# A change to a kernel

A Trainium2 kernel in Tile. Each change is traced through the code before it is run; then its result is given, and at the end why.

## The inputs

From the reference program:

~~~python
D_MODEL = 1024
BATCH = 1
SEQ = 512
DEPTH = 1
CHUNK = 64
Q_BLOCK = 128
GDN_HEADS = 4
GDN_HEAD_DIM = 128
GDN_WIDTH = GDN_HEADS * GDN_HEAD_DIM
GDN_CONV = 4
SB_HEADS = 8
SB_HEAD_DIM = 64
SB_WIDTH = SB_HEADS * SB_HEAD_DIM
SC_GROUPS = 8
SC_WIDTH = 512
SC_CONV = 3
N_BRANCH = 3
BRANCH_WIDTH = 512
D_FF = 4 * D_MODEL
EPS = 1e-6
_SIZES = (3 * GDN_WIDTH,
          GDN_WIDTH,
          GDN_HEADS,
          GDN_HEADS,
          3 * SB_WIDTH,
          SC_WIDTH,
          SC_WIDTH,
          SC_WIDTH,
          N_BRANCH * D_MODEL)
IN_PROJ_WIDTH = sum(_SIZES)
SPLIT_POINTS = tuple(int(s) for s in np.cumsum(_SIZES)[:-1])
kernel_name = "hybrid_gdn_stickbreak_shortconv_block"
_drawn_inputs = setup_inputs
def setup_inputs(seed: int = 0) -> dict:
    key = jax.random.key(seed)
    ks = jax.random.split(key, 16)
    f32 = jnp.float32
    def normal(k, shape, scale):
        return jax.random.normal(k, shape, f32) * scale
    def gain(k):
        return 1.0 + 0.02 * jax.random.normal(k, (DEPTH, D_MODEL), f32)
    dt = jnp.exp(jax.random.uniform(ks[5], (DEPTH, GDN_HEADS), f32, np.log(1e-3), np.log(1e-1)))
    return {
        "x": jax.random.normal(ks[0], (BATCH, SEQ, D_MODEL), f32),
        "norm_mix_pre": gain(ks[1]),
        "w_in": normal(ks[2], (DEPTH, D_MODEL, IN_PROJ_WIDTH), D_MODEL ** -0.5),
        "conv_qkv_w": normal(ks[3], (DEPTH, GDN_CONV, 3 * GDN_WIDTH), GDN_CONV ** -0.5),
        "gdn_a_log": jnp.log(jax.random.uniform(ks[4], (DEPTH, GDN_HEADS), f32, 1.0, 16.0)),
        "gdn_dt_bias": dt + jnp.log(-jnp.expm1(-dt)),
        "gdn_norm_w": 1.0 + 0.02 * jax.random.normal(ks[6], (DEPTH, GDN_HEAD_DIM), f32),
        "conv_sc_w": normal(ks[7], (DEPTH, SC_CONV, SC_WIDTH), SC_CONV ** -0.5),
        "w_branch": normal(ks[8], (DEPTH, N_BRANCH, BRANCH_WIDTH, D_MODEL), BRANCH_WIDTH ** -0.5),
        "w_out": normal(ks[9], (DEPTH, D_MODEL, D_MODEL), D_MODEL ** -0.5),
        "norm_mix_post": gain(ks[10]),
        "norm_ffn_pre": gain(ks[11]),
        "w_ff1": normal(ks[12], (DEPTH, D_MODEL, D_FF), D_MODEL ** -0.5),
        "w_ff2": normal(ks[13], (DEPTH, D_FF, D_MODEL), D_FF ** -0.5),
        "norm_ffn_post": gain(ks[14]),
    }
def setup_inputs(seed=0):
    import zlib
    import numpy as np
    out = dict(_drawn_inputs(seed))
    spreads = {}
    factors = {'gdn_norm_w': 21.737,
     'norm_mix_post': 10.551,
     'norm_ffn_pre': 37.306,
     'norm_ffn_post': 60.357}
    for name, (base, spread) in spreads.items():
        noise = np.random.default_rng([zlib.crc32(name.encode()), seed]).standard_normal(out[name].shape)
        drawn = base * np.exp(spread * noise) if base else spread * noise
        out[name] = __import__('jax').numpy.asarray(drawn.astype(out[name].dtype))
    for name, factor in factors.items():
        out[name] = (out[name] * factor).astype(out[name].dtype)
    return out
~~~

## The kernel

This version passes the check below. Parts that the changes do not touch are left out, as marked.

~~~python
from contextlib import ExitStack
import numpy as np
import concourse.bass as bass
import concourse.tile as tile
from concourse import mybir
from concourse._compat import with_exitstack
F32 = mybir.dt.float32
F32R = mybir.dt.float32r
AF = mybir.ActivationFunctionType
ALU = mybir.AluOpType
P = 128
D = 1024
KT = D // P
T = 512
NB = T // P
EPS = 1e-6
GH = 4
OFF = -1e4
CI_ID, CI_U, CI_V, CI_ONE, CI_NTRI, CI_I2, CI_X0 = 0, 128, 256, 384, 512, 640, 648
CW = 648 + 256
NU = 164
YD = {
# ... lines 23 to 41 left out
SBY = (7, 10)
NX = 2
PFM = 2
WN = 6
IY = (2, 8, 4)
HY = (3, 3, 1)
CY = (4, 1)
DY = (3, 3)
MY = (1,)
GY = (1, 1, 4, 2, 1, 1, 1)
XT = ((), (), (0,), (1, 2), (3, 4), (5, 6), (7,), ())
VW_NM, VW_CQ, VW_CS, VW_NF, VW_GN = 0, 8, 56, 68, 76
VW = 77
@with_exitstack
def trunk_kernel(ctx, tc, keys, xT, xtok, wst, wab, cst, vec, alog, dtb, wpost, wffn, wfpost, out):
    nc = tc.nc
    rf = lambda ap: ap.bitcast(F32)
    cp = ctx.enter_context(tc.tile_pool(name="cp", bufs=1))
    wp = ctx.enter_context(tc.tile_pool(name="wp", bufs=1))
    hp = ctx.enter_context(tc.tile_pool(name="hp", bufs=2))
    gp = ctx.enter_context(tc.tile_pool(name="gp", bufs=64))
    pp = ctx.enter_context(tc.tile_pool(name="pp", bufs=1, space=bass.MemoryType.PSUM))
    dp = ctx.enter_context(tc.tile_pool(name="dp", bufs=1, space=bass.MemoryType.DRAM))
    cnt = [0]
    def nm(s):
        cnt[0] += 1
        return f"{s}_{cnt[0]}"
    def g2(s, dt=F32, shape=(P, 512)):
        return gp.tile(list(shape), dt, tag="g2", name=nm(s))
    def bank(s="c"):
        return pp.tile([P, 512], F32, tag="c", bufs=5, name=nm(s))
    def mbank():
        return pp.tile([P, 512], F32, tag="mm", bufs=3, name=nm("mm"))
    def dep(later, earlier):
        tc.add_manual_dep(
            later.ins,
            earlier.ins.name,
            mybir.DependencyInfo(mybir.DependencyClass.NoSync, mybir.DependencyReason.DATA),
            reason="order of activation tables",
        )
    phase = [None, []]
    def act_phase(name):
        g = nc.scalar.preload_act_table_set(name)
        for e in phase[1]:
            dep(g, e)
        phase[0], phase[1] = g, []
    def act(*a, **k):
        x = nc.scalar.activation(*a, **k)
        dep(x, phase[0])
        phase[1].append(x)
        return x
    wprio = [100]
    class early:
        def __enter__(self):
            self.keep = tc.cur_priority
            tc.cur_priority = wprio[0]
        def __exit__(self, *a):
            wprio[0] = max(wprio[0] + 8, tc.cur_priority)
            tc.cur_priority = self.keep
    uprio = [50000]
    class urgent:
        def __enter__(self):
            self.keep = tc.cur_priority
            tc.cur_priority = uprio[0]
        def __exit__(self, *a):
            uprio[0] = max(uprio[0] + 8, tc.cur_priority)
            tc.cur_priority = self.keep
    startq = []
    lastw = [None]
    def wload(src, n=1024):
        with early():
            raw = wp.tile([P, n], F32, tag="raw", bufs=2, name=nm("raw"), padded_shape=[P, 1024])
            hl = wp.tile([P, 2, n], F32R, tag="hl", bufs=3, name=nm("hl"), padded_shape=[P, 2, 1024])
            x = lastw[0] = nc.sync.dma_start(raw, src)
            if startq:
                dep(x, startq[-1])
            nc.scalar.copy(hl[:, 0, :], raw)
            nc.vector.tensor_tensor(hl[:, 1, :], raw, rf(hl[:, 0, :]), ALU.subtract)
        return hl
    def wsrc(n, *key):
        if key not in keys:
            keys.append(key)
        return wst[keys.index(key)][:, :n]
    def sums(which, n):
        return [dp.tile([P, 1024], F32, tag=f"{which}{n}{u}", bufs=1, name=f"{which}{n}{u}") for u in range(8)]
    jobs = []
    def plan(t, of, plus):
        jobs.extend((t[u], of[u] if isinstance(of, list) else of(u), plus(u)) for u in range(8))
    def f1(k, n):
        return lambda u: ("ff1", k, n, u)
    def f2(k, n):
        return lambda u: ("ff2", n, 8 * k + u)
# ... lines 134 to 141 left out
    plan(S1, S5, f2(0, 0))
    quiet = [False]
    calls = [0]
    added = []
    LAG = 2
    def presum():
        if quiet[0]:
            return
        while added and (len(added) > LAG or not jobs):
            t, key = added.pop(0)
            nc.gpsimd.dma_start(t, wsrc(1024, *key), accum_op=ALU.add, max_dma_last_dim=4096)
        if jobs:
            t, of, plus = jobs.pop(0)
            with early():
                dep(nc.sync.dma_start(t, wsrc(1024, *of) if isinstance(of, tuple) else of), lastw[0])
            added.append((t, plus))
    def wnext(*key):
        return wload(wsrc(1024, *key))
    def mm(o, l, r, start=True, stop=True, more=False):
        return nc.tensor.matmul(o, l, r, start=start, stop=stop, skip_group_check=more)
    def mm3(o, whi, wlo, xhi, xlo, first, last):
        mm(o, whi, xhi, first, False)
        mm(o, whi, xlo, False, False)
        mm(o, wlo, xhi, False, last)
    def split(hi, lo, src):
        nc.scalar.copy(hi, src)
        nc.vector.tensor_tensor(lo, src, rf(hi), ALU.subtract)
    lanes = []
    class Lane:
        def __init__(self, width):
            self.width = width
            self.todo = []
            self.live = []
            lanes.append(self)
        def add(self, name, gen):
            self.todo.append((name, gen))
        def tick(self):
            while self.todo and len(self.live) < self.width:
                self.live.append([*self.todo.pop(0), 0, 0])
            for t in list(self.live):
                t[2] -= 1
                if t[2] > 0:
                    continue
                try:
                    t[2] = next(t[1]) + YD.get(t[0], {}).get(t[3], 0)
                    t[3] += 1
                except StopIteration:
                    self.live.remove(t)
        def busy(self):
            return bool(self.todo or self.live)
    def tick():
        for l in lanes:
            l.tick()
    def finish():
        while any(l.busy() for l in lanes):
            tick()
    tc.cur_priority = 100000
    act_phase("natural_log_exp_and_others")
    cs = cp.tile([P, 648], F32, name="cs")
    ident = cs[:, CI_ID:CI_ID + 128]
    U = cs[:, CI_U:CI_U + 128]
    ones = cs[:, CI_ONE:CI_ONE + 128]
    cr = cp.tile([P, 128], F32R, name="cr")
    vc = cp.tile([P, VW], F32, name="vc")
    half = cp.tile([P, 2], F32, name="half")
    nc.gpsimd.memset(half[:, 0:1], -0.5)
    nc.gpsimd.memset(half[:, 1:2], 0.5)
    p1 = ctx.enter_context(ExitStack())
    sm = p1.enter_context(tc.tile_pool(name="sm", bufs=1))
    wz, wr = g2("wz"), g2("wr", F32R)
    nc.vector.memset(wz, 0.0)
    nc.vector.tensor_copy(wr, wz)
    pw = bank("warm")
    for _ in range(WN):
        mm(pw, wr[:, 0:128], wr)
    xk = [g2("xk") for _ in range(KT)]
    xh, xl = ([g2(n, F32R) for _ in range(KT)] for n in ("xh", "xl"))
    wv, xt = {}, {}
    ss = cp.tile([P, NB, 2], F32, name="ss")
    with early():
        nc.scalar.dma_start(vc, vec)
    for k in range(KT):
        with early():
            nm_ = vc[:, VW_NM + k:VW_NM + k + 1]
            nc.sync.dma_start(xk[k], xT[:, k, :])
            raw = g2("raw")
            startq.append(nc.sync.dma_start(raw, wsrc(512, "v", k, 1)))
            if k % 2 == 0:
                w = wp.tile([P, 2, 1024], F32R, tag="hl", bufs=3, name=nm("hl"))
            wv[k] = w[:, :, k % 2 * 512:k % 2 * 512 + 512]
            nc.scalar.mul(xh[k], xk[k], nm_)
            nc.vector.scalar_tensor_tensor(xl[k], xk[k], nm_, rf(xh[k]), ALU.mult, ALU.subtract)
            split(wv[k][:, 0, :], wv[k][:, 1, :], raw)
            for j in XT[k]:
                b, hf = j // 2, j % 2
                t = g2("xt")
                nc.sync.dma_start(t, xtok[:, b, hf * 512:hf * 512 + 512])
                nc.scalar.activation(t, t, AF.Square, scale=1.0 / 32.0, accum_out=ss[:, b, hf:hf + 1])
            if k == 4:
                dep(nc.sync.dma_start(cs, cst[:, :648]), startq[-1])
    nc.vector.tensor_copy(cr, cs[:, CI_V:CI_V + 128])
    Vr = cr
    psv = [bank("psv") for _ in range(NB)]
    for k in range(KT):
        wh, wl = wv[k][:, 0, :], wv[k][:, 1, :]
        for b in range(NB):
            bs = slice(b * P, b * P + P)
            mm(psv[b], xh[k][:, bs], wh, k == 0, False)
            mm(psv[b], xh[k][:, bs], wl, False, False)
            mm(psv[b], xl[k][:, bs], wh, False, k == KT - 1)
    rstd = cp.tile([P, NB], F32, name="rstd")
    nc.gpsimd.tensor_tensor(rstd, ss[:, :, 0], ss[:, :, 1], ALU.add)
    nc.gpsimd.tensor_scalar(rstd, rstd, EPS, None, ALU.add)
    nc.gpsimd.tensor_tensor(rstd, rstd, half[:, 0:1].to_broadcast([P, NB]), ALU.pow)
    dg = g2("dg")
    for b in range(NB):
        nc.vector.tensor_scalar(dg[:, b * P:b * P + P], ident, rstd[:, b:b + 1], None, ALU.mult)
    rp = bank("rb")
    mm(rp, ones, dg)
    rb = g2("rb")
    nc.scalar.copy(rb, rp)
    hh = hp.tile([P, KT, T], F32R, tag="h16", name="hh")
    hl = hp.tile([P, KT, T], F32R, tag="h16", name="hl")
    for k in range(KT):
        nc.vector.scalar_tensor_tensor(xk[k], xk[k], vc[:, VW_NM + k:VW_NM + k + 1], rb, ALU.mult, ALU.mult)
        split(hh[:, k, :], hl[:, k, :], xk[k])
    VV = {}
    for b in range(NB):
        for q in range(2):
            t = VV[b, q] = g2("vv", F32R, (P, 4, 2, 64))
            src = psv[b][:, q * 256:q * 256 + 256].rearrange("p (h c) -> p h c", h=4)
            nc.scalar.mul(t[:, :, 0, :], src, rstd[:, b:b + 1])
            nc.vector.scalar_tensor_tensor(t[:, :, 1, :], src, rstd[:, b:b + 1], rf(t[:, :, 0, :]),
                                           ALU.mult, ALU.subtract)
    def proj(c0, x=False):
        calls[0] += 1
        if calls[0] > 5:
            presum()
        w = wnext("in", c0)
        wh = w[:, 0, :].rearrange("p (k c) -> p k c", k=KT)
        wl = w[:, 1, :].rearrange("p (k c) -> p k c", k=KT)
        ps = mbank()
        for k in range(KT):
            h_, l_ = (xh[k], xl[k]) if x else (hh[:, k, :], hl[:, k, :])
            mm3(ps, wh[:, k, :], wl[:, k, :], h_, l_, k == 0, k == KT - 1)
            if k in (2, 5, 7):
                tick()
        return ps
    al = sm.tile([P, GH], F32, name="al")
    dt = sm.tile([P, GH], F32, name="dt")
    nc.gpsimd.dma_start(al, alog.partition_broadcast(P))
    nc.gpsimd.dma_start(dt, dtb.partition_broadcast(P))
    wabr = sm.tile([P, KT, 8], F32, name="wabr")
    nc.gpsimd.dma_start(wabr, wab)
    wabs = sm.tile([P, KT, 16], F32R, name="wabs")
    nc.gpsimd.tensor_copy(wabs[:, :, 0:8], wabr)
    nc.gpsimd.tensor_tensor(wabs[:, :, 8:16], wabr, rf(wabs[:, :, 0:8]), ALU.subtract)
    def s16(s, dt_=F32):
        return sm.tile([P, NB, GH], dt_, name=s)
    a1, uu, t1, t2, s1, s2, ga, bb = (s16(n) for n in ("a1", "uu", "t1", "t2", "s1", "s2", "ga", "bb"))
    gah, gal, neG = s16("gah", F32R), s16("gal", F32R), s16("neG")
    eGl = sm.tile([P, 2, NB, GH], F32, name="eGl")
    eG, gl = eGl[:, 0], eGl[:, 1]
    def decay():
        psab = bank("psab")
        for k in range(KT):
            mm(psab[:16, :], wabs[:, k, :], hh[:, k, :], k == 0, False)
            mm(psab[:16, :], wabs[:, k, :], hl[:, k, :], False, k == KT - 1)
        abT = g2("abT")
        nc.scalar.copy(abT[:16, :], psab[:16, :])
        yield DY[0]
        psa = bank("psa")
        for b in range(NB):
            mm(psa[:, b * 8:b * 8 + 8], abT[:16, b * P:b * P + P], cs[:16, CI_I2:CI_I2 + 8])
        ea = sm.tile([P, GH], F32, name="ea")
        act(ea, al, AF.Exp)
        pab = psa[:, 0:32].rearrange("p (n e) -> p n e", e=8)
        nc.vector.tensor_tensor(a1, pab[:, :, 0:4], dt.unsqueeze(1).to_broadcast([P, NB, GH]), ALU.add)
        act(bb, pab[:, :, 4:8], AF.Exp, scale=-1.0)
        nc.scalar.activation(t1, a1, AF.Abs)
        act(uu, t1, AF.Exp, scale=-1.0)
        nc.vector.tensor_scalar(bb, bb, 1.0, 1e25, ALU.add, ALU.min)
        nc.vector.tensor_scalar(t1, uu, 2.0, None, ALU.add)
        nc.vector.reciprocal(t2, t1)
        nc.vector.tensor_tensor(s1, uu, t2, ALU.mult)
        nc.vector.tensor_tensor(s2, s1, s1, ALU.mult)
        nc.vector.tensor_scalar(t1, s2, 1.0 / 17.0, None, ALU.mult)
        for c in (15.0, 13.0, 11.0, 9.0, 7.0, 5.0, 3.0):
            nc.vector.scalar_tensor_tensor(t1, t1, 1.0 / c, s2, ALU.add, ALU.mult)
        nc.vector.scalar_tensor_tensor(t1, t1, 1.0, s1, ALU.add, ALU.mult)
        nc.vector.tensor_scalar(t1, t1, 2.0, None, ALU.mult)
        nc.vector.scalar_tensor_tensor(t1, a1, 0.0, t1, ALU.max, ALU.add)
        nc.vector.scalar_tensor_tensor(ga, t1, -1.0, ea.unsqueeze(1).to_broadcast([P, NB, GH]), ALU.mult, ALU.mult)
        nc.vector.tensor_copy(gah, ga)
        nc.vector.tensor_tensor(gal, ga, rf(gah), ALU.subtract)
        yield DY[1]
        psg = bank("psg")
        gaf = ga.rearrange("p n h -> p (n h)")
        mm(psg[:, 0:16], U, gaf)
        mm(psg[:, 16:32], ones, gaf)
        (act(eGl.rearrange("p a n h -> p (a n h)"), psg[:, 0:32], AF.Exp))
        nc.vector.tensor_scalar(neG, eG, -1.0, None, ALU.mult)
    DT = {}
    def decay_mats(hs):
        gus = {}
        for h in hs:
            for i, g in enumerate((gah, gal)):
                gus[h, i] = g2("gu", F32R, (P, NB, P))
                nc.gpsimd.tensor_tensor(
                    gus[h, i],
# ... lines 352 to 363 left out
    gnw = sm.tile([P, 1], F32, name="gnw")
    nc.vector.tensor_scalar(gnw, vc[:, VW_GN:VW_GN + 1], 128.0 ** 0.5, None, ALU.mult)
    qk, vT, gT, ktok, vs, AD, M1, M2, AQ, sqs, wD, ya = ({} for _ in range(12))
    def silu(t):
        act(t, t, AF.Silu)
    def conv(s, h, dst):
        raw = g2("cv")
        x = h == 0 and s < NX
        ps = proj(s * 512 + h * P, x)
        with urgent():
# ... lines 374 to 382 left out
    def gdn_proj(h):
        qk[h] = (g2("kT"), g2("qT"))
        vT[h] = g2("vT")
        conv(0, h, qk[h][1])
        conv(1, h, qk[h][0])
        conv(2, h, vT[h])
    def gdn_head(h):
        yield HY[0]
        ktok[h] = g2("ktok", F32, (P, NB, P))
        vs[h] = g2("vs", F32, (P, NB, P))
        sqs[h] = sm.tile([P, 2, NB], F32, name=nm("sqs"))
        pk = bank("pk")
        for n in range(NB):
            nc.tensor.transpose(pk[:, n * P:n * P + P], qk[h][0][:, n * P:n * P + P], ident)
        nc.scalar.copy(ktok[h].rearrange("p n d -> p (n d)"), pk)
        jk = g2("jk", F32, (P, NB, P))
        for n in range(NB):
            nc.scalar.activation(jk[:, n, :], ktok[h][:, n, :], AF.Square, accum_out=sqs[h][:, 0, n:n + 1])
        pq = bank("pq")
        for n in range(NB):
            nc.tensor.transpose(pq[:, n * P:n * P + P], qk[h][1][:, n * P:n * P + P], ident)
        for n in range(NB):
            nc.scalar.activation(jk[:, n, :], pq[:, n * P:n * P + P], AF.Square, accum_out=sqs[h][:, 1, n:n + 1])
        ske = sm.tile([P, NB], F32, tag="ske", bufs=2, name=nm("ske"))
        sv = sm.tile([P, NB], F32, tag="sv", bufs=2, name=nm("sv"))
        wd = sm.tile([P, NB], F32, tag="wd", bufs=2, name=nm("wd"))
        nc.vector.tensor_scalar(ske, sqs[h][:, 0, :], EPS, None, ALU.add)
        nc.gpsimd.tensor_tensor(sv, ske, half[:, 1:2].to_broadcast([P, NB]), ALU.pow)
        nc.vector.tensor_tensor(wd, ske, bb[:, :, h], ALU.mult)
        nc.vector.reciprocal(wd, wd)
        d = DT[h]
        nc.gpsimd.tensor_tensor(d, d, wd.unsqueeze(2).to_broadcast([P, NB, P]), ALU.mult)
        wD[h] = sm.tile([P, NB], F32, name=nm("wD"))
        nc.vector.tensor_copy(wD[h], d[:, :, P - 1])
        yield HY[1]
        pv = bank("pv")
        for n in range(NB):
            nc.tensor.transpose(pv[:, n * P:n * P + P], vT[h][:, n * P:n * P + P], ident)
        for n in range(NB):
            nc.scalar.mul(vs[h][:, n, :], pv[:, n * P:n * P + P], sv[:, n:n + 1])
        yield HY[2]
        AD[h] = g2("AD", F32, (P, NB, 32))
        M1[h], M2[h], AQ[h] = (g2(x, F32, (P, NB, P)) for x in ("M1", "M2", "AQ"))
        nc.gpsimd.memset(M1[h], 0.0)
        nc.gpsimd.memset(M2[h], 0.0)
        pg = bank("pg")
        for n in range(NB):
            mm(pg[:, n * P:n * P + P], qk[h][0][:, n * P:n * P + P], qk[h][0][:, n * P:n * P + P])
        pk_ = pg.rearrange("p (n c) -> p n c", n=NB)
        for b in range(4):
            r = slice(32 * b, 32 * b + 32)
            nc.vector.tensor_tensor(AD[h][r], pk_[r, :, r], d[r, :, r], ALU.mult)
        for t, r, c in ((M1, slice(0, 32), slice(32, 64)), (M1, slice(64, 96), slice(96, 128)),
                        (M2, slice(0, 64), slice(64, 128))):
            nc.vector.tensor_tensor(t[h][r, :, c], pk_[r, :, c], d[r, :, c], ALU.mult)
        yield GY[0]
        pg = bank("pg")
        for n in range(NB):
            mm(pg[:, n * P:n * P + P], qk[h][0][:, n * P:n * P + P], qk[h][1][:, n * P:n * P + P])
        nc.vector.tensor_tensor(AQ[h].rearrange("p n c -> p (n c)"), pg, d.rearrange("p n c -> p (n c)"), ALU.mult)
        yield GY[1]
    T64 = {}
    def gdn_inverse(h0):
        quiet[0] = True
        scr = dp.tile([2, NB, 4, 32, 32], F32, tag="scr", bufs=2, name=nm("scr"))
        scr2 = dp.tile([2, NB, 4, 32, 32], F32, tag="scr2", bufs=2, name=nm("scr2"))
        for hx in range(2):
            nc.gpsimd.dma_start(scr[hx].rearrange("n b e c -> (b e) n c"), AD[h0 + hx])
        L = sm.tile([P, 32, 32], F32, tag="L", bufs=1, name=nm("L"))
        for q in range(4):
            nc.gpsimd.dma_start(L[q::4], scr.rearrange("x n b e c -> (x n b) e c"))
        XX = g2("XX", F32, (P, 2, 8, 32))
        X, tmp = XX[:, 0], XX[:, 1]
        nc.gpsimd.dma_start(X.rearrange("p m i -> p (m i)"), cst[:, CI_X0:CI_X0 + 256])
        yield GY[2]
        for j in range(31):
            w = 31 - j
            nc.vector.tensor_tensor(
                tmp[:, :, :w],
                X[:, :, j].unsqueeze(2).to_broadcast([P, 8, w]),
                L[:, j, j + 1:].unsqueeze(1).to_broadcast([P, 8, w]),
                ALU.mult,
            )
            nc.vector.tensor_tensor(X[:, :, j + 1:], X[:, :, j + 1:], tmp[:, :, :w], ALU.subtract)
            if j % GY[3] == GY[3] - 1:
                yield 1
        nc.gpsimd.dma_start(scr2.rearrange("x n b (q m) c -> (x n b q) (m c)", q=4), X.rearrange("p m i -> p (m i)"))
        yield IY[0]
        tc_ = g2("tc", F32, (P, 2 * NB, 32))
        nc.gpsimd.dma_start(tc_, scr2.rearrange("x n b e c -> (b e) (x n) c"))
        TT, TN = {}, {}
        quiet[0] = False
        yield IY[1]
        for h in (h0, h0 + 1):
            TT[h] = g2("TT", F32, (P, NB, P))
            TN[h] = g2("TN", F32, (P, NB, P))
            nc.gpsimd.memset(TT[h], 0.0)
            o = NB * (h - h0)
            for b in range(4):
                r = slice(32 * b, 32 * b + 32)
                nc.vector.tensor_copy(TT[h][r, :, r], tc_[r, o:o + NB, :])
            nc.vector.transpose(TN[h].rearrange("p u c -> p (u c)"), TT[h].rearrange("p u c -> p (u c)"))
        yield IY[2]
        PM = {}
        for h in (h0, h0 + 1):
            pa = bank("pa")
            for n in range(NB):
                mm(pa[:, n * P:n * P + P], M1[h][:, n, :], TN[h][:, n, :])
            PM[h] = g2("PM", F32, (P, NB, P))
            nc.scalar.copy(PM[h].rearrange("p u c -> p (u c)"), pa)
            yield GY[4]
        for h in (h0, h0 + 1):
            pb = bank("pb")
            for n in range(NB):
                mm(pb[:, n * P:n * P + P], PM[h][:, n, :], TT[h][:, n, :])
            T64[h] = g2("T64", F32, (P, NB, P))
            nc.vector.tensor_tensor(
                T64[h].rearrange("p u c -> p (u c)"), TT[h].rearrange("p u c -> p (u c)"), pb, ALU.subtract)
            yield GY[5]
        for h in (h0, h0 + 1):
            hl_.add(f"ch{h}", gdn_chain(h))
    def gdn_chain(h):
        S = None
        ot = vs[h]
        so = sm.tile([P, NB], F32, name=nm("so"))
        Sh = g2("S", F32, (P, NB, P))
        for n in range(NB):
            ct = g2("ct", F32, (P, 4, P))
            bs = slice(n * P, n * P + P)
            oq = None
            if n == 0:
                R = vs[h][:, 0, :]
            else:
                pc = bank("pc")
                mm(pc[:, 0:128], qk[h][0][:, bs], S)
                mm(pc[:, 128:256], qk[h][1][:, bs], S)
                R = ct[:, 0, :]
                nc.vector.scalar_tensor_tensor(R, pc[:, 0:128], neG[:, n, h:h + 1], vs[h][:, n, :],
                                               ALU.mult, ALU.add)
                oq = ct[:, 1, :]
                nc.scalar.mul(oq, pc[:, 128:256], eG[:, n, h:h + 1])
                yield CY[h // 2]
            p2 = bank("p2")
            mm(p2[:, 0:128], T64[h][:, n, :], R)
            z0 = ct[:, 2, :]
            nc.vector.tensor_copy(z0, p2[:, 0:128])
            yield CY[h // 2]
            p3 = bank("p3")
            mm(p3[:, 0:128], M2[h][:, n, :], z0)
            Y = ct[:, 3, :]
# ... lines 533 to 543 left out
            if n < NB - 1:
# ... lines 545 to 550 left out
                S = Sn
# ... lines 552 to 559 left out
        f = sm.tile([P, NB], F32, tag="f", bufs=2, name=nm("f"))
# ... lines 561 to 574 left out
    QC = nc.scalar.copy
    def sb_proj(i):
# ... lines 577 to 591 left out
        with urgent():
            for e, sr, dr in rows:
                K = Kt[2 * i + e]
                nc.scalar.copy(K[sr, :], pk[sr, :])
                nc.vector.tensor_tensor(K[dr, :], pk[sr, :], rf(K[sr, :]), ALU.subtract)
    def keep_before(ap, n):
        nc.gpsimd.affine_select(ap, ap, pattern=[[0, n], [-1, 128]], compare_op=ALU.is_ge, fill=OFF, base=-1,
                                channel_multiplier=1)
    SEG = (((3, 0),), ((2, 0), (0, 384)), ((1, 0),))
    N = (512, 512, 256)
    DIAG = ((384, 1), (256, 2), (128, 1))
    def sb_head(h):
        pz = [bank("z") for _ in range(3)]
        for j in range(3):
            for b, c0 in SEG[j]:
                n, bs = 128 * b + 128, slice(b * P, b * P + P)
                mm(pz[j][:, c0:c0 + n], Qh[h][:, bs], Kt[h][:, :n], True, False)
                mm(pz[j][:, c0:c0 + n], Ql[h][:, bs], Kt[h][:, :n], False, True)
        w, z, c = ([g2(s) for _ in range(3)] for s in ("w", "z", "c"))
        for j in range(3):
# ... lines 612 to 644 left out
    def sb_out(h, a):
# ... lines 646 to 649 left out
        for j in range(2):
            for sb in range(NB):
                mm(pav[:, sb * P:], vv[sb], a[sb][j], j == 0 and sb == 0, j == 1 and sb == NB - 1)
        if e == 0:
            y32[i] = g2("y32")
# ... lines 655 to 674 left out
            nc.vector.scalar_tensor_tensor(ct[:, d:], raw[:, :512 - d], wi(i), ct[:, d:], ALU.mult, ALU.add)
        ps = proj(4104 + g * P)
        with urgent():
            nc.vector.tensor_tensor(ct, ct, ps, ALU.mult)
        yc[g] = (g2("yc", F32R), g2("yc", F32R))
        split(yc[g][0], yc[g][1], ct)
    sbl, avl, gl_, hl_ = Lane(1), Lane(2), Lane(1), Lane(2)
    def gdn_gate(h):
        gT[h] = g2("gT")
        ps = proj(1536 + h * P)
        with urgent():
            nc.scalar.copy(gT[h], ps)
    def gdn_pair(h0):
        for h in (h0, h0 + 1):
            yield from gdn_head(h)
        yield from gdn_inverse(h0)
    def gdn_silus(h0):
        for h in (h0, h0 + 1):
            for t in (qk[h][0], qk[h][1], vT[h], gT[h]):
                silu(t)
            nc.vector.tensor_scalar(gT[h], gT[h], gnw, None, ALU.mult)
    gl_.add("decay", decay())
    for h in (0, 1):
        gdn_proj(h)
    gl_.add("mats0", decay_mats((0, 1)))
    for h in (0, 1):
        gdn_gate(h)
    act_phase("silu_and_others")
    gdn_silus(0)
    act_phase("natural_log_exp_and_others")
    gl_.add("pair0", gdn_pair(0))
    for i in range(4):
        sb_proj(i)
        sbl.add(f"sb{2 * i}", sb_head(2 * i))
        sbl.add(f"sb{2 * i + 1}", sb_head(2 * i + 1))
        if i < 2:
            sc_group(2 * i)
            sc_group(2 * i + 1)
        else:
            gdn_proj(i)
    gl_.add("mats2", decay_mats((2, 3)))
    for h in (2, 3):
        gdn_gate(h)
    while sbl.busy() or avl.busy() or gl_.busy():
        tick()
    act_phase("silu_and_others")
    gdn_silus(2)
    act_phase("sigmoid_and_others")
    gl_.add("pair2", gdn_pair(2))
    tick()
    mp = {}
    def gate_branch(dm, i, y):
        sg = g2("sg")
        ps = proj(5128 + i * D + dm * P)
        with urgent():
            act(sg, ps, AF.Sigmoid)
        w = wload(wsrc(512, "br", i, dm), 512)
        ps = mbank()
        for k in range(4):
            c = slice(k * P, k * P + P)
            mm3(ps, w[:, 0, c], w[:, 1, c], y[k][0], y[k][1], k == 0, k == 3)
            if k in (1, 3):
                tick()
        with urgent():
            nc.vector.tensor_tensor(sg, sg, ps, ALU.mult)
        return sg
    for dm in range(8):
        a = gate_branch(dm, 1, yb)
        b = gate_branch(dm, 2, yc)
        mp[dm] = g2("mp")
        nc.vector.tensor_tensor(mp[dm], a, b, ALU.add)
    finish()
    mg, wo = [], []
    def load_wo(u):
        src = wsrc(1024, "out", u // 4, u % 4)
        with early():
            for j in range(2):
                t = (g2("wo", F32R), g2("wo", F32R))
                raw = g2("raw")
                nc.sync.dma_start(raw, src[:, j * 512:j * 512 + 512])
                split(t[0], t[1], raw)
                wo.append(t)
    for dm in range(8):
        load_wo(dm)
        a = gate_branch(dm, 0, ya)
        nc.vector.tensor_tensor(a, a, mp[dm], ALU.add)
        t = (g2("mg", F32R), g2("mg", F32R))
        split(t[0], t[1], a)
        mg.append(t)
    wpo = [g2("wpo") for _ in range(2)]
    wff = [g2("wff") for _ in range(2)]
    for hf in range(2):
        fs = slice(hf * 512, hf * 512 + 512)
        nc.gpsimd.dma_start(wpo[hf], wpost[fs].partition_broadcast(P))
        nc.gpsimd.dma_start(wff[hf], wffn[fs].partition_broadcast(P))
    st = sm.tile([P, NB, 8], F32, name="st")
    def rs(col, b, a0, a1):
        nc.vector.tensor_scalar(st[:, b, col:col + 1], a0, a1, EPS, ALU.add, ALU.add)
        nc.gpsimd.tensor_tensor(st[:, b, col:col + 1], st[:, b, col:col + 1], half[:, 0:1], ALU.pow)
        return st[:, b, col:col + 1]
    FB, op = {}, {}
    homes = [hp.tile([P, 4, 4, 256], F32R, tag="h16", name=nm("h2")) for _ in range(2)]
    for j, (p_, q_) in enumerate(((("A", 0, 0), "X"), (("A", 1, 0), ("A", 1, 1)))):
        op[p_] = [[homes[j][:, e, 2 * g:2 * g + 2, :] for g in range(2)] for e in range(2)]
        op[q_] = [[homes[j][:, 2 + e, 2 * g:2 * g + 2, :] for g in range(2)] for e in range(2)]
    x1d = dp.tile([NB, 2, P, 512], F32, tag="x1d", bufs=1, name="x1d")
    yo, x1s = {}, {}
    def sq_sum(src, dst):
        jk = sm.tile([P, 512], F32, tag="r", bufs=2, name=nm("r"))
        nc.scalar.activation(jk, src, AF.Square, scale=1.0 / 32.0, accum_out=dst)
    def load_x1(b):
        for hf in range(2):
            x1s[b, hf] = g2("x1")
            nc.gpsimd.dma_start(x1s[b, hf], xtok[:, b, hf * 512:hf * 512 + 512])
    def out_k(ps, b, hf, k):
        bs = slice(b * P, b * P + P)
        w = wo[hf * 8 + k]
        mm(ps, mg[k][0][:, bs], w[0], k == 0, False)
        mm(ps, mg[k][0][:, bs], w[1], False, False)
        mm(ps, mg[k][1][:, bs], w[0], False, k == KT - 1)
    def out_evac(ps, b, hf):
        sq_sum(ps, st[:, b, hf:hf + 1])
        yo[b, hf] = g2("y")
        nc.vector.tensor_tensor(yo[b, hf], wpo[hf], ps, ALU.mult)
    def out_norm(b):
        x1 = [x1s[b, 0], x1s[b, 1]]
        r = rs(2, b, st[:, b, 0:1], st[:, b, 1:2])
        for hf in range(2):
            nc.vector.scalar_tensor_tensor(x1[hf], yo[b, hf], r, x1[hf], ALU.mult, ALU.add)
            sq_sum(x1[hf], st[:, b, 3 + hf:4 + hf])
            nc.sync.dma_start(x1d[b, hf], x1[hf])
        r = rs(5, b, st[:, b, 3:4], st[:, b, 4:5])
        h2 = [g2("h2") for _ in range(2)]
        for hf in range(2):
            nc.vector.scalar_tensor_tensor(h2[hf], x1[hf], r, wff[hf], ALU.mult, ALU.mult)
        return h2
    def out_transpose(b, h2):
        i, ts_ = b // 2, slice(b % 2 * P, b % 2 * P + P)
        for q in range(2):
            pt = bank("pt")
            for j in range(4):
                nc.tensor.transpose(pt[:, j * P:j * P + P], h2[q][:, j * P:j * P + P], ident)
            p3 = pt.rearrange("p (k c) -> p k c", k=4)
            if b % 2 == 0:
                FB[i, q] = [g2("F", F32, (P, 2, 256)) for _ in range(2)]
            for g in range(2):
                nc.scalar.copy(FB[i, q][g][:, :, ts_], p3[:, 2 * g:2 * g + 2, :])
        if b % 2 == 0:
            return
        if i == 0:
            combine(("A", 0, 0), FB[0, 0])
            FB["X"] = [g2("X", F32, (P, 2, 256)) for _ in range(2)]
            combine("X", FB["X"], FB[0, 1], FB[0, 0])
        else:
            combine(("A", 1, 0), FB[1, 0])
            combine(("A", 1, 1), FB[1, 1])
            combine("Y", FB["X"], FB[1, 1], FB["X"])
            combine("Z", FB[1, 0], FB[1, 0], FB["X"])
            combine("W", FB[0, 1], FB[0, 1], FB[1, 1])
    def combine(name, o, a=None, b=None):
        if name not in op:
            op[name] = [[g2("op", F32R, (P, 2, 256)) for _ in range(2)] for _ in range(2)]
        for g in range(2):
            if a is not None:
                nc.vector.tensor_tensor(o[g], a[g], b[g], ALU.subtract)
            split(op[name][0][g], op[name][1][g], o[g])
# ... lines 841 to 846 left out
    for b in range(NB):
        out_evac(po[b], b, 0)
    h2s = {}
    for b in range(NB):
        if b < 2:
            load_x1(b + 2)
        ps = bank("po")
        for k in range(KT):
            out_k(ps, b, 1, k)
        out_evac(ps, b, 1)
        h2s[b] = out_norm(b)
        if b >= 2:
            out_transpose(b - 2, h2s[b - 2])
    aT = [[], []]
    X, W = [], []
    ready, after = [], [None, None]
    flat = lambda t: t.rearrange("p j c -> p (j c)")
    for i in range(2):
        aT[i].extend([None] * 16)
    NJ, NR = 4, 3
    stats = [(g2("ahi", F32R, (P, 2, 256)), g2("alo", F32R, (P, 2, 256))) for _ in range(NJ)]
    raws = [[(slice(0, 512), g2("rw")), (slice(512, 1024), g2("rw"))] for _ in range(NR)]
    turn = {"s": 0, "r": 0, "w": 0}
    def ring(what, of):
        turn[what] += 1
        return of[(turn[what] - 1) % len(of)]
    both = (slice(0, 1024),)
    def right(src, plus=None, second=True):
        if second and turn["w"] == NR:
            raws.clear()
            for _ in range(2):
                t = hp.tile([P, 4, 1024], F32, tag="h16", name=nm("ch"))
                raws.extend([(both[0], t[:, i, :])] for i in range(4))
        if not second and turn["r"] % (NR + 2) >= NR:
            turn["r"] += 1
            raw = [(both[0], wp.tile([P, 1024], F32, tag="raw", bufs=2, name=nm("raw")))]
        elif not second:
            raw = raws[turn["r"] % (NR + 2)]
            turn["r"] += 1
        else:
            raw = raws[turn["w"] % len(raws)]
        for c, r in raw:
            x = nc.sync.dma_start(r, src[:, c])
            dep(x, lastw[0])
            lastw[0] = x
            if plus is not None:
                nc.gpsimd.dma_start(r, plus[:, c], accum_op=ALU.add)
        turn["w"] += second
        if not second or turn["w"] % 4:
            hl = wp.tile([P, 2, 1024], F32R, tag="hl", bufs=3, name=nm("hl"))
            hl = (hl[:, 0, :], hl[:, 1, :])
        else:
            hl = [wp.tile([P, 1024], F32R, tag="raw", bufs=2, name=nm("hl4")) for _ in range(2)]
        for c, r in raw:
            after[0] = nc.scalar.copy(hl[0][:, c], r)
            after[1] = nc.vector.tensor_tensor(hl[1][:, c], r, rf(hl[0][:, c]), ALU.subtract)
        return hl
    def block(k, n):
        return lambda u: wsrc(1024, *f2(k, n)(u))
    def stat(t):
        hi, lo = ring("s", stats)
        split(flat(hi), flat(lo), flat(t))
        return hi, lo
    def unit(left, block, u):
        with early():
            src = block(u)
            return stat(left(u)), right(*src) if isinstance(src, tuple) else right(src)
    A10 = lambda u: aT[1][u]
    wsum = {"M1": F1, "M5": F5, "M6": F6, "M7": F7, "M2": f1(0, 0), "M3": f1(1, 1), "M4": f1(1, 0)}
    left = {"M1": "Y", "M2": ("A", 1, 0), "M3": "X", "M4": ("A", 1, 1), "M5": ("A", 0, 0), "M6": "Z", "M7": "W"}
    done = [0]
    def ff1_product(m, ps, u, first):
        done[0] += 1
        if done[0] % 4 == 0:
            presum()
        b = wsum[m]
        with early():
            w = right(b[u] if isinstance(b, list) else wsrc(1024, *b(u)), None, False)
        hi, lo = op[left[m]]
        for j in range(2):
            o = ps[:, j * 256:j * 256 + 256]
            for k in range(4):
                c = slice(k * 256 + j * P, k * 256 + j * P + P)
                xh_, xl_ = hi[k // 2][:, k % 2, :], lo[k // 2][:, k % 2, :]
                mm(o, w[0][:, c], xh_, first and j == 0 and k == 0, False, True)
                mm(o, w[0][:, c], xl_, False, False, True)
                mm(o, w[1][:, c], xh_, False, k == 3, True)
    def new(i, f):
        aT[i][f] = g2("aT", F32, (P, 2, 256))
        return flat(aT[i][f])
    def relu2(o, src):
        r = sm.tile([P, 512], F32, tag="r", bufs=2, name=nm("r"))
        x = nc.scalar.activation(r, src, AF.Relu)
        if ready:
            dep(x, after[0])
        x = nc.vector.tensor_tensor(o, r, src, ALU.mult)
        if ready:
            dep(x, after[1])
    def tt(o, a, b, op_):
        nc.vector.tensor_tensor(o, a, b, op_)
    pb = {}
    def step(m, u):
        if m == "M3":
            pb["R", u] = mbank()
            ff1_product(m, pb["R", u], u, True)
            nc.scalar.copy(new(1, 8 + u), pb["R", u])
        elif m == "M2":
            pb["Q", u] = bank("Q")
            ff1_product(m, pb["Q", u], u, True)
            d = flat(aT[1][8 + u])
            tt(d, d, pb["Q", u], ALU.subtract)
        elif m == "M5":
            ff1_product(m, pb["R", u], u, False)
            relu2(new(0, 8 + u), pb["R", u])
        elif m == "M4":
            ff1_product(m, pb["Q", u], u, False)
            g = new(0, u)
            tt(g, flat(aT[1][8 + u]), pb["Q", u], ALU.add)
            tt(g, g, pb["R", u], ALU.subtract)
            relu2(new(1, u), pb["Q", u])
        elif m == "M1":
            pb["S", u] = mbank()
            ff1_product(m, pb["S", u], u, True)
            d = flat(aT[1][8 + u])
            tt(d, d, pb["S", u], ALU.add)
        elif m == "M6":
            pb["V", u] = bank("V")
            ff1_product(m, pb["V", u], u, True)
            d = flat(aT[1][8 + u])
            tt(d, d, pb["V", u], ALU.add)
            if u == 7:
                ready.append(unit(A10, block(0, 0), 0))
            relu2(d, d)
        else:
            ff1_product(m, pb["S", u], u, False)
            g = flat(aT[0][u])
            tt(g, g, pb["S", u], ALU.add)
            if u == 7:
                ready.append(unit(A10, block(0, 0), 1))
            relu2(g, g)
            X.append(g2("X", F32, (P, 2, 256)))
            tt(flat(X[-1]), flat(aT[0][8 + u]), g, ALU.subtract)
            W.append(aT[0][8 + u])
            tt(flat(W[-1]), flat(W[-1]), flat(aT[1][8 + u]), ALU.subtract)
    step("M3", 0)
    step("M3", 1)
    out_transpose(2, h2s[2])
    step("M5", 0)
    out_transpose(3, h2s[3])
    step("M5", 1)
    for m in ("M2", "M4", "M1", "M6", "M7"):
        step(m, 0)
        if m in ("M2", "M4"):
            step(m, 1)
    for m in ("M1", "M6", "M7"):
        step(m, 1)
    for u in range(2, 8):
        for m in ("M3", "M2", "M5", "M4", "M1", "M6", "M7"):
            step(m, u)
    wfp = sm.tile([P, D], F32, tag="L", bufs=1, name="wfp")
    nc.gpsimd.dma_start(wfp, wfpost.partition_broadcast(P))
    NU2 = 8
    A = {(i, k): aT[i][8 * k:8 * k + 8] for i in range(2) for k in range(2)}
    ou, x1a = {}, {}
    def product(ps, left, block, first, tail=0):
        def go(tb, a, w, f, l):
            ts_ = slice(tb * P, tb * P + P)
            for j in range(2):
                c = slice(j * 512, j * 512 + 512)
                mm(ps[tb], a[0][:, j, ts_], w[0][:, c], f and j == 0, False, not first)
                mm(ps[tb], a[0][:, j, ts_], w[1][:, c], False, False, not first)
                mm(ps[tb], a[1][:, j, ts_], w[0][:, c], False, l and j == 1, not first)
        kept = []
        for u in range(NU2):
            a, w = ready.pop(0) if ready else unit(left, block, u)
            if u >= NU2 - tail:
                kept.append((a, w, u == NU2 - 1))
                continue
            for tb in range(2):
                go(tb, a, w, first and u == 0, u == NU2 - 1)
        for tb in range(2):
            for a, w, l in kept:
                go(tb, a, w, False, l)
            yield tb
    def banks2(s):
        return [bank(s) for _ in range(2)]
    def sub(a, b, o):
        nc.vector.tensor_tensor(flat(o), flat(a), flat(b), ALU.subtract)
        return o
    def evac(src, b, hf):
        fs = slice(hf * 512, hf * 512 + 512)
        jk = sm.tile([P, 512], F32, tag="r", bufs=2, name=nm("r"))
        nc.scalar.activation(jk, src, AF.Square, scale=1.0 / 32.0, accum_out=st[:, b, 6 + hf:7 + hf])
        ou[b, hf] = g2("ou")
        nc.vector.tensor_tensor(ou[b, hf], wfp[:, fs], src, ALU.mult)
    def store(b):
        r = rs(2, b, st[:, b, 6:7], st[:, b, 7:8])
        for q in range(2):
            nc.vector.scalar_tensor_tensor(ou[b, q], ou[b, q], r, x1a[b, q], ALU.mult, ALU.add)
            nc.sync.dma_start(out[b * P:b * P + P, q * 512:q * 512 + 512], ou[b, q])
    d, ga = ([g2(n) for _ in range(2)] for n in ("d", "ga"))
    Q = banks2("Q")
    for tb in product(Q, A10, block(0, 0), True):
        nc.scalar.copy(d[tb], Q[tb])
    R = banks2("R")
    for tb in product(R, lambda u: X[u], block(1, 1), True):
        nc.vector.tensor_tensor(d[tb], R[tb], d[tb], ALU.subtract)
    for tb in product(Q, lambda u: A[1, 1][u], block(1, 0), False):
        evac(Q[tb], 2 + tb, 0)
        nc.vector.tensor_tensor(ga[tb], Q[tb], d[tb], ALU.add)
    for tb in product(R, lambda u: A[0, 0][u], lambda u: S5[u], False):
        evac(R[tb], tb, 1)
        nc.vector.tensor_tensor(ga[tb], ga[tb], R[tb], ALU.subtract)
    S = banks2("S")
    for tb in product(S, lambda u: sub(A[1, 1][u], X[u], X[u]), lambda u: S1[u], True):
        nc.vector.tensor_tensor(d[tb], S[tb], d[tb], ALU.add)
    for b in range(NB):
        for hf in range(2):
            x1a[b, hf] = g2("x1a")
            nc.gpsimd.dma_start(x1a[b, hf], x1d[b, hf])
    V = banks2("V")
    for tb in product(V, lambda u: sub(A[1, 0][u], X[u], X[u]), lambda u: S6[u], True):
        nc.vector.tensor_tensor(d[tb], V[tb], d[tb], ALU.add)
        evac(d[tb], 2 + tb, 1)
# ... lines 1071 to 1075 left out
_SHAPES = {
# ... lines 1077 to 1102 left out
    def cols(w, c0, n=128):
        return w[:, c0:c0 + n].reshape(-1, P, n).transpose(1, 0, 2)
    def unit(kind, *i):
        if kind == "v":
            return cols(w_in[P * i[0]:P * (i[0] + i[1])], 3080, 512)
        if kind == "in":
            return cols(w_in, i[0])
        if kind == "br":
            return cols(w_branch[i[0]], i[1] * P)
        if kind == "out":
            return cols(w_out[256 * i[1]:256 * i[1] + 256], i[0] * 512, 512)
        if kind == "ff1":
            return cols(w_ff1[512 * i[0]:512 * i[0] + 512], 2048 * i[1] + 256 * i[2], 256)
        return cols(w_ff2[256 * i[1]:256 * i[1] + 256], i[0] * 512, 512)
# ... lines 1117 to 1136 left out
def kernel(**inputs):
    import concourse.bacc as _bacc
    from concourse.bass_utils import run_bass_kernel_spmd as _run
    nc = _bacc.Bacc("TRN2", target_bir_lowering=False, num_devices=1)
    args = [nc.dram_tensor(n, s, F32, kind="ExternalInput").ap() for n, s in _SHAPES.items()]
    keys = []
    o = nc.dram_tensor("out", (T, D), F32, kind="ExternalOutput").ap()
    with tile.TileContext(nc) as tc:
        trunk_kernel(tc, keys, *args, o)
    arrays = _layout(keys, **inputs)
    r = _run(nc, [arrays], core_ids=[0])
    return np.asarray(r.results[0]["out"]).reshape(1, T, D)
~~~

## The check

Each version is built for the chip and then run in the instruction-level simulator with its race detector on. The run must end, and the outputs must be finite and agree with the reference within bounds. A version can fail by a data race, a semaphore race, a deadlock, NaN or inf, wrong values, a read of memory that it has not written, or a refusal by the build. The simulator fills memory that was never written with NaN and refuses most reads of bytes that still belong to an earlier tile. Tile gives a tile its slot at its first write; tiles of one tag take their slots in the order in which the code first writes them, while other ready work may be reordered; a deadlock over slots is found when the kernel is built. The race detector takes semaphore waits and drains, with what follows from them, as order. Queue order serves between TensorE's matmuls and transposes, except in the row-tile case below; on another engine it does not order a compute instruction's write after an earlier compute instruction's read, whatever the distance. It also counts as data races, when nothing orders them, two engines on one PSUM bank and 32-partition quadrant, reads included; two matmuls from different row tiles of one tiling mode into one bank and quadrant; and two Pool instructions in which different Q7 cores both read or both write the same 16 partitions, the cores being counted from each operand's start partition. A wait on an engine's compute instruction covers its earlier compute instructions. Most reads of SBUF or PSUM bytes last written under another tensor's name are refused, padding included.

## Change 1, to the kernel above

~~~diff
--- before.py
+++ after.py
@@ -745,6 +745,7 @@
         nc.vector.tensor_tensor(mp[dm], a, b, ALU.add)
     finish()
     mg, wo = [], []
+    quiet[0] = True
     def load_wo(u):
         src = wsrc(1024, "out", u // 4, u % 4)
         with early():
@@ -917,7 +918,7 @@
     done = [0]
     def ff1_product(m, ps, u, first):
         done[0] += 1
-        if done[0] % 4 == 0:
+        if done[0] > 5 and done[0] % 3 == 0:
             presum()
         b = wsum[m]
         with early():
@@ -945,6 +946,7 @@
     def tt(o, a, b, op_):
         nc.vector.tensor_tensor(o, a, b, op_)
     pb = {}
+    import sys; print("jobs left", len(jobs), file=sys.stderr)
     def step(m, u):
         if m == "M3":
             pb["R", u] = mbank()
@@ -988,6 +990,7 @@
             tt(flat(X[-1]), flat(aT[0][8 + u]), g, ALU.subtract)
             W.append(aT[0][8 + u])
             tt(flat(W[-1]), flat(W[-1]), flat(aT[1][8 + u]), ALU.subtract)
+    quiet[0] = False
     step("M3", 0)
     step("M3", 1)
     out_transpose(2, h2s[2])
~~~

### Trace

1. The hunks in order.
- Hunk 1 sets `quiet[0] = True` after `finish()`, before the last eight `gate_branch(dm, 0, ya)` calls. It touches the gate in `presum()`, hence the DRAM tiles made by `sums`.
- Hunk 2 changes the `presum()` condition in `ff1_product` from every 4th call to `done[0] > 5 and done[0] % 3 == 0`.
- Hunk 3 prints `len(jobs)` to stderr. It emits no instruction.
- Hunk 4 sets `quiet[0] = False` before `step("M3", 0)`.

2. What `presum()` carries. Each unquiet call pops at most one job (`if jobs: t, of, plus = jobs.pop(0)`), which is the first write of one DRAM tile. The accumulate follows under `while added and (len(added) > LAG or not jobs)`. With LAG = 2, three entries stay pending after a steady call. Finishing J jobs therefore takes J issuing calls plus one more that sees `jobs` empty and flushes. Is there a final drain loop? No printed line has one; `presum` is called only in `proj` and `ff1_product`.

3. How many jobs? Lines 134 to 141 are left out. The printed readers name F1, F5, F6, F7 (in `wsum`) and S5, S1, S6 (in `product`), each indexed by u = 0..7. `plan` adds eight jobs per list. Seven lists give at least 56 jobs, and `plan(S1, S5, f2(0, 0))` is the last. J = 56 needs 57 effective calls. S1 holds jobs 48 to 55.

4. Calls from `proj` before `finish()`. `gdn_proj` gives 4 × 3 = 12 and the gates give 4. `sb_proj` and `sc_group` are partly left out; the column layout (q and k for four pairs, three 512-wide short-conv inputs in four groups) gives 8 and 12. The branches 1 and 2 give 16. The total is 52, and `calls[0] > 5` removes 5, leaving 47.

5. Calls lost to the existing quiet span. `gdn_inverse` sets `quiet[0] = True`, yields GY[2] = 4, then yields 1 at each odd j of 31 trips (GY[3] = 2, so 15 yields), then IY[0] = 2: 21 ticks. For pair0 the ticks come three per `proj`, so about 7 calls are lost. For pair2 each `gate_branch` gives 3 + 2 = 5 ticks, so about 4 calls are lost. YD is left out and may shift this. Since every yield costs at least one tick, at least 17 ticks pass, or about 5 + 3 = 8 calls.

6. Before the change: 47 − 11 = 36, plus 8 from `gate_branch(dm, 0, ya)`, plus 56 / 4 = 14 from the ff1 products, is 58. This meets 57 with one call to spare, which agrees with the passing code.

7. After the change the eight calls return at `if quiet[0]: return`. `ff1_product` runs 7 × 8 = 56 times; the condition holds at done = 6, 9, ..., 54, which is 17 calls. The total is 36 + 17 = 53. Even with the smallest quiet span of step 5 it is 47 − 8 + 17 = 56, still one under 57.

8. Do the F sums suffer first? At `step("M3", 0)` 36 jobs are issued and 33 accumulated. If the F lists are planned first (their order is unseen), all 32 are complete. Under that order this use is sound, and the delay only reaches the S lists.

9. The S lists at the end. With 53 issued, jobs 53, 54 and 55 are never popped, so S1[5], S1[6], S1[7] have no writer. Jobs 50 to 52 are still in `added`, so S1[2..4] lack their addend. The reader is `product(S, ..., lambda u: S1[u], True)`, whose `right` issues `nc.sync.dma_start(r, src[:, c])` for all u = 0..7. Could something later write them? Nothing printed between does; lines 841 to 846 are left out and precede the ff1 products.

10. The remaining points. `quiet[0] = False` does not clash with a live `gdn_inverse`, because `finish()` emptied every lane. Keys for `("ff2", 0, u)` are still registered through `block(0, 0)`, so no `wst` key is lost. The print is harmless.

11. Weighing. The job queue is short by about four calls. The first product to show it is S: u = 2 takes an incomplete sum, which would only give wrong values later, while u = 5 reads a DRAM tile that was never written, which stops the run at the read. Had the quiet span been as short as possible, only missing addends would remain and wrong values would result. The forecast is a read of unwritten memory.

Verdict before the run: it reads memory that it has not written, or goes out of bounds (chance of passing: 10 in 100).

### Result

The version produced NaN or inf.

~~~text
NonfiniteError: S15_125 has 131072 nan elements, 100%
~~~

## Trying a fix

Step 9 found it: `S15_125` is `S1[5]`, job 53 of 0 to 55, and all 131072 = 128 × 1024 elements are unwritten. `S1[6]` and `S1[7]` share the fault, and `S1[2..4]` lack addends. The repair empties `jobs` and `added` before any `S` list is read.

~~~diff
--- before.py
+++ after.py
@@ -1007,4 +1007,6 @@
         for m in ("M3", "M2", "M5", "M4", "M1", "M6", "M7"):
             step(m, u)
+    while jobs or added:
+        presum()
     wfp = sm.tile([P, D], F32, tag="L", bufs=1, name="wfp")
     nc.gpsimd.dma_start(wfp, wfpost.partition_broadcast(P))
~~~

With 53 jobs issued, the loop makes four calls: three pop `S1[5..7]`, and the fourth finds `jobs` empty and flushes `added`. It ends because `quiet[0]` is False there. No SBUF, PSUM or DRAM tile is added, and the unit keys are those of the passing version. The remaining risk is an `F` list planned late in left-out lines, whose missing addends the NaN would have hidden. A pass is likely. Chance of passing: 91 in 100.

The patched version passed the check.

The pass confirms that draining the queue before the `S` lists are read removes the fault; it tests neither the 53 nor the missing addends alone, and it was not run on a chip. "job 53 of 0 to 55" leans on left-out lines 134 to 141; the loop does not need the count. The patch cures the fault and keeps every hunk. It gives up spreading the last jobs over the products. The condition in `ff1_product` is another place to mend.

## Why change 1 failed

`presum()` is the only printed writer of the sum tiles, and a call issues at most one job. The queue therefore has to get as many effective calls as it has jobs, plus one that flushes, before `S1`, the list planned last, is read. The rule comes from the code; the NaN fill is the checker's way of showing it. Before the change nothing but the call count protected these lines: about 36 earlier calls, the eight branch calls and 14 from `done[0] % 4 == 0` gave about 58.

By the code a chip would be harmed too: the sum tiles without a writer would hold whatever HBM held, and the three before them would lack their addends (not run).

The trace in hindsight. The trace foresaw a load of a never-written S1 tile, and the message shows that tile's NaN fill. Steps 7 and 9 decided it, and they hold: 36 + 17 = 53 makes S1[5] the first tile without a writer. The verdict named a read of unwritten memory, while the checker reported the same read as NaN. Steps 3, 4, 5 and 8 rested on left-out lines: the list of plans and its order, `sb_proj`, `sc_group` and `YD`. The result fits a queue that stopped three jobs before its end, which is 53 if there are 56 jobs, and it excludes step 11's alternative with only missing addends. The missing addends of S1[2] to S1[4] (step 9) were not shown by a run of their own; the patched version empties both lists, so by the code it does not have them.

To carry over. When a change gates or thins the calls that drain a build-time work queue with no final flush, count the effective calls against the jobs plus the flushing call, and name the tiles left without a writer.
